# A change to a kernel

A Trainium2 kernel in raw Bass. Each change is traced through the code before it is run; then its result is given, and at the end why.

## The inputs

From the reference program:

~~~python
D_MODEL = 1024
BATCH = 1
SEQ = 2048
DEPTH = 1
DEC_BATCH = 8
DEC_SEQ = 16
PAST_LEN = 128
CHUNK = 64
Q_BLOCK = 128
RMS_EPS = 1e-6
ATTN_WIDTH = D_MODEL // 2
A_HEAD_DIM = 64
A_HEADS = ATTN_WIDTH // (2 * A_HEAD_DIM)
QK_A = A_HEADS * 2 * A_HEAD_DIM
REC_WIDTH = D_MODEL - ATTN_WIDTH
R_HEADS = 4
R_DV = REC_WIDTH // R_HEADS
R_DK = 128
FK_R = R_HEADS * R_DK
SPLITS = list(np.cumsum([QK_A, QK_A, ATTN_WIDTH, FK_R, FK_R, REC_WIDTH])[:].tolist())
IN_COLS = 2 * QK_A + ATTN_WIDTH + 2 * FK_R + 2 * REC_WIDTH
MIX_WIDTH = ATTN_WIDTH + REC_WIDTH
N_GROUPS = 4
EXPERTS_PER_GROUP = 8
N_EXPERTS = N_GROUPS * EXPERTS_PER_GROUP
TOP_K = 2
D_EXPERT = 512
ROW_BLOCK = 128
kernel_name = "hymba_diffattn_hgrn2_hmoe_stream"
F32 = jnp.float32
_drawn_inputs = setup_inputs
def setup_inputs(seed: int = 0) -> dict:
    key = jax.random.key(seed)
    ks = jax.random.split(key, 24)
    nrm = lambda k, s, sc: jax.random.normal(k, s, F32) * sc
    gain = lambda k, s: 1.0 + 0.02 * jax.random.normal(k, s, F32)
    return {
        "x_prompt": nrm(ks[0], (BATCH, SEQ, D_MODEL), 1.0),
        "x_sample": nrm(ks[1], (DEC_BATCH, DEC_SEQ, D_MODEL), 1.0),
        "cache_k": nrm(ks[2], (DEPTH, DEC_BATCH, PAST_LEN, A_HEADS, 2 * A_HEAD_DIM), 1.0),
        "cache_v": nrm(ks[3], (DEPTH, DEC_BATCH, PAST_LEN, A_HEADS, 2 * A_HEAD_DIM), 1.0),
        "state_rec": nrm(ks[4], (DEPTH, DEC_BATCH, R_HEADS, R_DK, R_DV), 0.5),
        "w_in": nrm(ks[5], (DEPTH, D_MODEL, IN_COLS), D_MODEL ** -0.5),
        "lam_q1": nrm(ks[6], (DEPTH, A_HEAD_DIM), 0.1),
        "lam_k1": nrm(ks[7], (DEPTH, A_HEAD_DIM), 0.1),
        "lam_q2": nrm(ks[8], (DEPTH, A_HEAD_DIM), 0.1),
        "lam_k2": nrm(ks[9], (DEPTH, A_HEAD_DIM), 0.1),
        "subln_w": gain(ks[10], (DEPTH, 2 * A_HEAD_DIM)),
        "lb_param": nrm(ks[11], (DEPTH + 1, FK_R), 0.5),
        "gnorm_w": gain(ks[12], (DEPTH, R_DV)),
        "w_out": nrm(ks[13], (DEPTH, MIX_WIDTH, D_MODEL), MIX_WIDTH ** -0.5),
        "norm1_w": gain(ks[14], (DEPTH, D_MODEL)),
        "norm2_w": gain(ks[15], (DEPTH, D_MODEL)),
        "w_group": nrm(ks[16], (DEPTH, D_MODEL, N_GROUPS), D_MODEL ** -0.5),
        "w_router": nrm(ks[17], (DEPTH, D_MODEL, N_EXPERTS), D_MODEL ** -0.5),
        "w_e_gate": nrm(ks[18], (DEPTH, N_EXPERTS, D_MODEL, D_EXPERT), D_MODEL ** -0.5),
        "w_e_up": nrm(ks[19], (DEPTH, N_EXPERTS, D_MODEL, D_EXPERT), D_MODEL ** -0.5),
        "w_e_down": nrm(ks[20], (DEPTH, N_EXPERTS, D_EXPERT, D_MODEL), D_EXPERT ** -0.5),
        "final_w": gain(ks[21], (D_MODEL,)),
    }
def setup_inputs(seed=0):
    import zlib
    import numpy as np
    out = dict(_drawn_inputs(seed))
    spreads = {}
    factors = {'lam_k2': 6.252,
     'subln_w': 2.707,
     'gnorm_w': 12.038,
     'final_w': 7.493,
     'lam_q1': 3.599,
     'norm2_w': 4.285}
    for name, (base, spread) in spreads.items():
        noise = np.random.default_rng([zlib.crc32(name.encode()), seed]).standard_normal(out[name].shape)
        drawn = base * np.exp(spread * noise) if base else spread * noise
        out[name] = __import__('jax').numpy.asarray(drawn.astype(out[name].dtype))
    for name, factor in factors.items():
        out[name] = (out[name] * factor).astype(out[name].dtype)
    return out
~~~

## The kernel

This version passes the check below. Parts that the changes do not touch are left out, as marked.

~~~python
from contextlib import ExitStack
import concourse.bass as bass
from concourse import mybir
P = 128
D = 1024
DC = D // P
SEQ = 2048
NT = SEQ // P
TILES = NT + 1
HEADS = 4
HW = 512
EPS = 1e-6
N_GRP = 4
N_EXP = 32
LOGITS = N_GRP + N_EXP
D_EXP = 512
QUEUE = TILES * P
PAD_ROWS = P // 2
N_BLOCKS = 2 * TILES + N_EXP - 1
# ... lines 20 to 24 left out
I32 = mybir.dt.int32
# ... lines 26 to 30 left out
AX = mybir.AxisListType
# ... lines 32 to 35 left out
class Chain:
    def __init__(self, eng, sem):
        self.eng, self.sem, self.base, self.n = eng, sem, 0, 0
    def loop(self, i, per_iter):
        self.start, self.n = self.base + self.n, 0
        self.base = i * per_iter + self.start
# ... lines 42 to 44 left out
        self.base, self.n = self.start + trips * self.per_iter, 0
    def after(self, ins):
        ins.then_inc(self.sem, 1)
        self.n += 1
        self.eng.wait_ge(self.sem, self.base + self.n)
# ... lines 50 to 54 left out
    def sem(name):
        held.append(nc.alloc_semaphore(name))
        return held[-1]
# ... lines 58 to 61 left out
def wait(eng, sem, value):
    if not isinstance(value, int) or value > 0:
        eng.wait_ge(sem, value)
# ... lines 65 to 73 left out
def project(nc, dr, consts):
    ident = consts["ident"]
    with ExitStack() as ctx:
        sb = lambda n, s, d=F32: ctx.enter_context(nc.sbuf_tensor(n, s, d))
        ps = lambda n, s, d=F32: ctx.enter_context(nc.psum_tensor(n, s, d))
        sem = stage_semaphores(nc, ctx)
# ... lines 80 to 99 left out
        gate = sb("gate", [P, HW])
        gnrow = sb("gnorm_row", [P, P])
        diff = sb("level_decay", [P, 2, HW])
        X = sb("level_operand", [P, 2, HW])
# ... lines 104 to 120 left out
        lps = [ps(f"level_psum{s}", [P, HW]) for s in range(2)]
# ... lines 122 to 153 left out
        def _(sp):
# ... lines 155 to 159 left out
            sp.dma_start(n1[:, :], dr["norm1_w"].to_broadcast([P, D])).then_inc(row_in, 16)
# ... lines 161 to 209 left out
        def _(pool):
# ... lines 211 to 226 left out
            pool.affine_select(out=rowmask[:, :], in_=rowmask[:, :], compare_op=ALU.is_ge, fill=0.0, base=DEC - 1,
                               pattern=[[DEC, DEC_B]], channel_multiplier=-1).then_inc(masks_ok, 1)
# ... lines 229 to 251 left out
        def _(act):
            chain = Chain(act, act_step)
            act.sem_inc(z_act, 1)
            act.wait_ge(row_in, 64)
            act.wait_ge(consts["sem"], consts["n"])
# ... lines 257 to 290 left out
            def expg(t, u):
                act.wait_ge(z_dve, 4 * t + 5)
                wait(act, orow_ok, t)
                nc.scalar.activation(gate[:, :], gr[:, u, :], ACT.Exp, scale=-1.0).then_inc(eg_ok, 1)
# ... lines 295 to 351 left out
        def _(dve):
            chain = Chain(dve, dve_step)
            dve.sem_inc(z_dve, 1)
            tt, ts, stt = nc.vector.tensor_tensor, nc.vector.tensor_scalar, nc.vector.scalar_tensor_tensor
            dve.wait_ge(row_in, 64)
            dve.wait_ge(consts["sem"], consts["n"])
# ... lines 358 to 361 left out
            tt(oml[:, :], lbp[:, 1, :], lbp[:, 0, :], ALU.subtract).then_inc(lb_e, 1)
# ... lines 363 to 367 left out
            dve.sem_inc(s_ok, 1)
            def make_h(t):
                dve.wait_ge(rstd_ok, t + 1)
                wait(dve, hT_ps, t)
                stt(out=h[:, :], in0=x[:, :], scalar=st[:, 2:3], in1=n1[:, :], op0=ALU.mult, op1=ALU.mult).then_inc(h_ok, 1)
# ... lines 373 to 381 left out
            def forget(t, u):
# ... lines 383 to 389 left out
                ts(k[:, u, :], F[:, :], -1.0, 1.0, ALU.mult, ALU.add).then_inc(f_ok, 1)
            def silu_q(t, u):
# ... lines 392 to 394 left out
                tt(q[:, u, :], qraw[:, :], eq[:, :], ALU.mult).then_inc(qk_ok, 1)
            def scan(t, u):
# ... lines 397 to 399 left out
                nc.vector.tensor_tensor_scan(bcum[:, u, :], reset[:, :], F[:, :], 0.0, ALU.mult, ALU.add).then_inc(b_ok, 1)
            def decayed(t, u):
# ... lines 402 to 407 left out
                tt(kd[:, :], k[:, u, :], dl[:, :], ALU.mult).then_inc(qek_ok, 1)
            def operand(t, u, pos, m):
# ... lines 410 to 416 left out
                tt(v(X[:, s, :])[:, :, 1, :], v(q[:, u, :])[:, :, 1, :], v(diff[:, s, :])[:, :, 1, :], ALU.mult).then_inc(X_ok, 1)
            def merge(t, pos, m):
                dve.wait_ge(lv_ps, 8 * t + pos + 1)
                dve.sem_inc(merge_turn, 1)
# ... lines 421 to 611 left out
            pe.wait_ge(consts["sem"], consts["n"])
# ... lines 613 to 635 left out
def attend(nc, dr, consts):
    ident = consts["ident"]
# ... lines 638 to 646 left out
    def each_head(eng, step, chain=None, per_head=0):
# ... lines 648 to 658 left out
    with ExitStack() as ctx:
        sb = lambda n, s, d=F32: ctx.enter_context(nc.sbuf_tensor(n, s, d))
        ps = lambda n, s, d=F32: ctx.enter_context(nc.psum_tensor(n, s, d))
        sem = stage_semaphores(nc, ctx)
# ... lines 663 to 679 left out
        q_in, k_in, v_in = ([sem(f"att_{n}_loaded{g}") for g in range(4)] for n in "qkv")
# ... lines 681 to 687 left out
        fac_ok, w1_ok, stand = sem("factors_ready"), sem("second_map_weighed"), sem("p2_pool_stand")
# ... lines 689 to 691 left out
        def _(sp):
# ... lines 693 to 700 left out
            with sp.Fori(0, HEADS) as h:
                for i in range(NT):
                    sp.wait_ge(o_ok, h * NT + i + 1)
                    sp.dma_start(att[i][:, bass.ds(h * P, P)], o[:, i % 2, :]).then_inc(att_out[i % 2], 16)
                    sp.wait_ge(att_out[i % 2], (h * (NT // 2) + i // 2) * 16 + 16)
                    sp.sem_inc(o_free, 1)
        @block.gpsimd
        def _(pool):
            with pool.Fori(0, HEADS) as h:
                for i in range(NT):
                    pool.wait_ge(fac_ok, h * NT + i + 1)
                    for s in range(NSEG[i]):
                        k0, kw = seg_of(i)[s]
                        p1 = pr[:, i % 4, 1, k0 * P:(k0 + kw) * P]
                        pool.sem_inc(stand, 1)
                        pool.tensor_scalar(p1, p1, fac[:, i % 2, 1, s:s + 1], 1.0, ALU.mult, ALU.mult).then_inc(w1_ok, 1)
        @block.scalar
        def _(act):
            act.sem_inc(e_ok, 2)
            act.sem_inc(wt_sb, 2)
# ... lines 721 to 757 left out
        def _(dve):
            chain = Chain(dve, dve_step)
            tt, ts, stt = nc.vector.tensor_tensor, nc.vector.tensor_scalar, nc.vector.scalar_tensor_tensor
            red = nc.vector.tensor_reduce
            dve.sem_inc(o_free, 2)
            dve.wait_ge(lam_in, 64)
            chain.after(tt(lamv[:, 0:4:2, :], lamv[:, 0:4:2, :], lamv[:, 1:4:2, :], ALU.mult))
            red(lamd[:, 2:4], lamv[:, 0:4:2, :], AX.X, ALU.add).then_inc(lam_e, 1)
# ... lines 766 to 768 left out
            tt(coef[:, 1:2], lamd[:, 1:2], lamd[:, 0:1], ALU.subtract).then_inc(lam_e, 1)
# ... lines 770 to 779 left out
            def seg_max(h, i, s):
# ... lines 781 to 786 left out
                red(nmax[:, i % 2, :, s:s + 1], sp_[:, :, 0:kw * P], AX.X, ALU.max, negate=True).then_inc(m_ok, 1)
            def row_max(h, i):
                dve.wait_ge(m_ok, h * PER_HEAD + BASE[i] + NSEG[i])
                red(tot[:, i % 2, 0:2], nmax[:, i % 2, :, 0:NSEG[i]], AX.X, ALU.min).then_inc(nM_ok, 1)
# ... lines 791 to 801 left out
            def weigh(h, i, s):
# ... lines 803 to 806 left out
                stt(out=pr[:, r, 0, c], in0=pr[:, r, 0, c], scalar=fac[:, b, 0, s:s + 1], in1=pr[:, r, 1, c],
                    op0=ALU.mult, op1=ALU.add).then_inc(w_ok, 1)
# ... lines 809 to 813 left out
            def step(h, i):
                cur = NSEG[i] if i < NT else 0
                h1, i1, mid = tile_before(h, i, 1)
                h3, i3, done = tile_before(h, i, 3)
# ... lines 818 to 837 left out
        def _(pe):
            pe.sem_inc(pv, 2)
# ... lines 840 to 851 left out
            def turn(h, i, s):
# ... lines 853 to 860 left out
                if s == NSEG[i] - 1:
                    pe.wait_ge(tg_ps, n + 1)
                    pe.sem_inc(wt_tile, 1)
# ... lines 864 to 889 left out
def attend_sample(nc, dr, consts):
    ident = consts["ident"]
    scale = 64 ** -0.5
    WIN = P + DEC
    with ExitStack() as ctx:
        sb = lambda n, s, d=F32: ctx.enter_context(nc.sbuf_tensor(n, s, d))
        ps = lambda n, s, d=F32: ctx.enter_context(nc.psum_tensor(n, s, d))
        sem = stage_semaphores(nc, ctx)
# ... lines 898 to 935 left out
        def _(pool):
# ... lines 937 to 941 left out
            pool.affine_select(out=own, in_=own, compare_op=ALU.is_ge, fill=HIDDEN, base=DEC - 1,
                               pattern=[[DEC, DEC_B], [0, DEC]], channel_multiplier=-1).then_inc(hide_ok, 1)
# ... lines 944 to 956 left out
        def _(dve):
            chain = Chain(dve, step)
            tt, ts, stt = nc.vector.tensor_tensor, nc.vector.tensor_scalar, nc.vector.scalar_tensor_tensor
            red = nc.vector.tensor_reduce
            dve.wait_ge(lam_in, 64)
            chain.after(tt(lamv[:, 0:4:2, :], lamv[:, 0:4:2, :], lamv[:, 1:4:2, :], ALU.mult))
            red(lamd[:, 2:4], lamv[:, 0:4:2, :], AX.X, ALU.add).then_inc(lam_e, 1)
# ... lines 964 to 968 left out
            tt(coef[:, 1:2], lamd[:, 1:2], lamd[:, 0:1], ALU.subtract).then_inc(lam_e, 1)
# ... lines 970 to 973 left out
            for h in range(HEADS):
# ... lines 975 to 986 left out
                red(nM[:, :], s_sb[:, :, :], AX.X, ALU.max, negate=True).then_inc(m_ok, 1)
# ... lines 988 to 991 left out
                stt(out=s_sb[:, 0, :], in0=s_sb[:, 0, :], scalar=rz[:, 0:1], in1=s_sb[:, 1, :], op0=ALU.mult,
                    op1=ALU.add).then_inc(w_ok, 1)
# ... lines 994 to 1000 left out
        def _(pe):
            pe.wait_ge(kc_in, 16)
            for h in range(HEADS):
                hc = slice(h * P, (h + 1) * P)
                wait(pe, kT_ok, h)
                for b in range(DEC_B):
                    mm = pe.transpose(kps[:, b // 4, (b % 4) * P:(b % 4 + 1) * P], kc[:, b, hc], ident[:, :])
# ... lines 1008 to 1019 left out
                for b in range(2):
                    mm = pe.transpose(tps[:, b * P:(b + 1) * P], s_sb[:, 0, b * P:(b + 1) * P], ident[:, :])
                mm.then_inc(t_ps, 1)
                pe.wait_ge(t_ok, h + 1)
                pe.wait_ge(vc_in, 16)
                for b in range(DEC_B):
                    pe.matmul(ops[:, hc], ww[:, b * P:(b + 1) * P], vc[:, b, hc], start=(b == 0), stop=False)
                mm = pe.matmul(ops[:, hc], wn[:, :], vn[:, hc], start=False, stop=True)
# ... lines 1028 to 1034 stand in the diff
        ps = lambda n, s, d=F32: ctx.enter_context(nc.psum_tensor(n, s, d))
        sem = stage_semaphores(nc, ctx)
        wo = sb("w_out_sb", [P, DC, D])
        wr = sb("w_router_sb", [P, DC, LOGITS])
        n2 = sb("norm2_row", [P, D])
        sub = sb("subln_row", [P, P])
        m = sb("mix", [P, 2, D])
        x = sb("x_res", [P, 2, D])
        mT = sb("mix_T", [P, 2, DC, P])
        h = sb("h2", [P, 2, D])
        hT = sb("h2_T", [P, DC, P])
        junk = sb("square_out4", [P, D], BF16)
        ast = sb("att_stats", [P, 2, 12])
        st = sb("norm2_stats", [P, 4])
        zero = sb("zero_rows", [PAD_ROWS, D])
        glog = sb("group_logits", [P, 8])
        elog = sb("expert_logits", [P, N_EXP])
        elm = sb("masked_logits", [P, N_EXP])
# ... lines 1053 to 1056 left out
        oh = sb("one_hot", [P, 2, 2, N_EXP])
        both = sb("both_hot", [P, 2, N_EXP])
        place = sb("place", [P, N_EXP])
        hit = sb("hit", [P, 2, N_EXP])
        pos = sb("position", [P, 2])
        posi = sb("position_index", [P, 2, 2], U32)
        cnt = sb("expert_count", [P, N_EXP])
        slot = sb("slot_number", [P, TILES, 2], U32)
        init = sb("table_init", [109, 5, P], U32)
        e_of = sb("expert_row", [P, N_EXP])
        g_of = sb("group_row", [P, N_EXP])
        q_of = sb("queue_start_row", [P, N_EXP])
        tri = sb("earlier_tokens", [P, P])
        ones = sb("ones", [P, P])
        full = sb("entry_there", [P, N_EXP, TILES])
        rank = sb("entry_rank", [P, N_EXP * TILES])
        en_of = sb("entry_number", [P, N_EXP * TILES])
        ee_of = sb("entry_expert", [P, N_EXP, TILES])
        th_of = sb("entry_start", [P, TILES])
# ... lines 1076 to 1081 stand in the diff
        mps = ps("mix_T_psum", [P, 2, HW])
        yps = ps("y_psum", [P, 2, HW])
        hps = ps("h2_T_psum", [P, 2, HW])
        lps = ps("logit_psum", [P, HW])
        rps = ps("rank_psum", [P, 2, N_EXP])
        wo_in, rows_in = sem("w_out_loaded"), sem("stage4_rows_loaded")
# ... lines 1088 to 1097 left out
        stand, pool_stand = sem("dve_stand"), sem("pool_stand")
        blk_in, blk_ok, blk_ps = sem("block_rows_loaded"), sem("block_rows_as_floats"), sem("block_rows_in_psum")
        lst_ok, lst_ps, zero_ok = sem("list_ready"), sem("list_in_psum"), sem("zero_rows_ready")
# ... lines 1101 to 1104 left out
        def steps(eng, step, chain=None, per_step=0, last=NT):
            step(0, 0)
            step(1, 1)
            with eng.Fori(1, last // 2) as i:
# ... lines 1109 to 1119 left out
        def _(sp):
            sp.sem_inc(h_free, 2)
            def load_mix(t, u):
                wait(sp, mT_ps, t - 1)
                sp.dma_start(m[:, u, 0:HW], row(dr["att"], t)).then_inc(m_in[u], 16)
                sp.dma_start(m[:, u, HW:D], row(dr["rec"], t)).then_inc(m_in[u], 16)
# ... lines 1126 to 1129 left out
            def step(t, u):
                if isinstance(t, int) and t == 0:
# ... lines 1132 to 1135 left out
                    sp.dma_start(n2[:, :], dr["norm2_w"].to_broadcast([P, D])).then_inc(rows_in, 16)
# ... lines 1137 to 1143 left out
                if there(t - 1):
# ... lines 1145 to 1147 left out
                    sp.sem_inc(h_free, 1)
            with nc.allow_non_contiguous_dma(reason="router columns are short rows"):
                steps(sp, step, last=NT - 2)
# ... lines 1151 to 1154 left out
        def _(pool):
            chain = Chain(pool, pool_step)
            kw = dict(allow_small_or_imprecise_dtypes=True)
            chain.after(pool.iota(init[:, :, :], [[0, 5], [1, P]], base=2 * TILES * P, channel_multiplier=0))
            pool.dma_start(dr["table"].rearrange("(a b) r o -> a (b r o)", b=5), init[:, :, :].rearrange("a b r -> a (b r)")).then_inc(tab_out, 16)
            pool.iota(slot[:, :, :], [[2 * P, TILES], [1, 2]], base=0, channel_multiplier=2)
            pool.iota(e_of[:, :], [[1, N_EXP]], base=0, channel_multiplier=0, **kw)
            pool.iota(g_of[:, :], [[1, N_GRP], [0, N_EXP // N_GRP]], base=0, channel_multiplier=0, **kw)
            pool.iota(q_of[:, :], [[QUEUE, N_EXP]], base=0, channel_multiplier=0, **kw)
            pool.iota(en_of[:, :], [[1, N_EXP * TILES]], base=0, channel_multiplier=0, **kw)
# ... lines 1165 to 1170 stand in the diff
            pool.memset(zero[:, :], 0.0).then_inc(zero_ok, 1)
            pool.memset(ones[:, :], 1.0)
            chain.after(pool.memset(tri[:, :], 1.0))
            pool.affine_select(out=tri[:, :], in_=tri[:, :], compare_op=ALU.is_gt, fill=0.0, base=0,
                               pattern=[[1, P]], channel_multiplier=-1).then_inc(iota_ok, 1)
            pool.sem_inc(sc_free, 2)
            pool.wait_ge(tab_out, 16)
            def step(t, u):
                if there(t - 2):
                    pool.wait_ge(pos_ok, t)
                    pool.sem_inc(pool_stand, 1)
                    for c in range(2):
                        pool.indirect_dma_start(
                            out=dr["table"].rearrange("a r o -> (a r) o"),
                            out_offset=bass.IndirectOffsetOnAxis(ap=posi[:, u, c:c + 1], axis=0),
                            in_=slot_now[:, u, c:c + 1], in_offset=None).then_inc(sc_out, 16)
                    pool.wait_ge(sc_out, 32 * (t - 1))
                    pool.sem_inc(sc_free, 1)
            slot_now = posi[:, :, :]
            slot_now = keep["slot_now"]
            steps(pool, step)
            pool.wait_ge(lst_ok, 1)
            pool.indirect_dma_start(out=blk_rows[:, :], out_offset=None, in_=dr["table"].rearrange("a r o -> a (r o)"),
                                    in_offset=bass.IndirectOffsetOnAxis(ap=blk_at[:, :], axis=0)).then_inc(blk_in, 16)
        @block.scalar
        def _(act):
            chain = Chain(act, act_step)
            eps = consts["eps"][:, 0:1]
            def att_stats(t, u):
                act.wait_ge(m_in[u], 32 * (t // 2) + 32 if isinstance(t, int) else (t - u) * 16 + 32)
# ... lines 1201 to 1229 left out
            act.wait_ge(consts["sem"], consts["n"])
# ... lines 1231 to 1235 left out
        def _(dve):
            chain = Chain(dve, dve_step)
            tt, ts, stt = nc.vector.tensor_tensor, nc.vector.tensor_scalar, nc.vector.scalar_tensor_tensor
            red, cp = nc.vector.tensor_reduce, nc.vector.tensor_copy
# ... lines 1240 to 1251 left out
            def residual(t, u, half):
                c = slice(half * HW, (half + 1) * HW)
                dve.wait_ge(x_in[u], 16 * (t // 2) + 16 if isinstance(t, int) else (t - u) * 8 + 16)
                dve.wait_ge(y_ps, 2 * t + half + 1)
                tt(y[:, bass.ds(t, 1), c].rearrange("p o n -> p (o n)"), yps[:, half, :], x[:, u, c], ALU.add).then_inc(y_ok, 1)
            def copy_mT(t, u):
                dve.wait_ge(mT_ps, t + 1)
                cp(mT[:, u, 4:8, :].rearrange("p c t -> p (c t)"), mps[:, 1, :]).then_inc(mT_dve, 1)
            def route(t, u):
# ... lines 1261 to 1263 left out
                dve.sem_inc(stand, 1)
                chain.after(nc.vector.max(gtop[:, :], glog[:, :]))
                ts(rt[:, 0:1], gtop[:, 0:1], -1.0, None, ALU.mult).then_inc(gm_ok, 1)
# ... lines 1267 to 1272 left out
                dve.sem_inc(stand, 1)
                chain.after(nc.vector.max(etop[:, :], elm[:, :]))
                tt(rt[:, 2:3], etop[:, 1:2], etop[:, 0:1], ALU.subtract).then_inc(ev_ok, 1)
# ... lines 1276 to 1280 left out
                tt(both[:, u, :], oh[:, u, 0, :], oh[:, u, 1, :], ALU.add).then_inc(both_ok, 1)
            def gate(t):
# ... lines 1283 to 1288 left out
            def positions(t, u):
# ... lines 1290 to 1299 left out
                cp(slot_now[:, u, :], slot[:, bass.ds(t, 1), :].rearrange("p o c -> p (o c)")).then_inc(pos_ok, 1)
            slot_now = keep["slot_now"]
            def step(t, u):
# ... lines 1303 to 1310 left out
                if there(t - 2):
                    gate(t - 2)
                if there(t - 1):
                    dve.wait_ge(hT_ps, t)
                    cp(hT[:, 4:8, :].rearrange("p c t -> p (c t)"), hps[:, 1, :]).then_inc(hT_dve, 1)
# ... lines 1316 to 1323 left out
            dve.sem_inc(pos_ok, 1)
            chain.after(ts(sub[:, :], sub[:, :], 1.0 - LAM_INIT, None, ALU.mult))
            mix(0, 0)
            copy_mT(0, 0)
            steps(dve, step, chain, 19)
            chain.after(tt(full[:, :, :], cnt[:, :, None].to_broadcast([P, N_EXP, TILES]),
                           th_of[:, None, :].to_broadcast([P, N_EXP, TILES]), ALU.is_gt))
            fl = full[:, :, :].rearrange("p e j -> p (e j)")
# ... lines 1332 to 1337 stand in the diff
            chain.after(tt(one_row[:, :], rank[:, :], ee_of[:, :, :].rearrange("p e j -> p (e j)"), ALU.mult))
# ... lines 1339 to 1353 stand in the diff
            def turn_mix(t, u):
                pe.wait_ge(mix_ok, t + 1)
                wait(pe, mT_act, t)
                wait(pe, mT_dve, t)
                for c in range(DC):
                    mm = pe.transpose(mps[:, c // 4, (c % 4) * P:(c % 4 + 1) * P], m[:, u, c * P:(c + 1) * P], ident[:, :])
                mm.then_inc(mT_ps, 1)
            def project_out(t, u, half):
                pe.wait_ge(mT_act, t + 1)
                pe.wait_ge(mT_dve, t + 1)
                wait(pe, y_ok, 2 * t - 1 + half)
                if isinstance(t, int) and t == 0:
                    pe.wait_ge(wo_in, 16)
                for c in range(DC):
                    mm = pe.matmul(yps[:, half, :], mT[:, u, c, :], wo[:, c, half * HW:(half + 1) * HW],
                                   start=(c == 0), stop=(c == DC - 1))
                mm.then_inc(y_ps, 1)
            def turn_h(t, u):
# ... lines 1372 to 1374 left out
                for c in range(DC):
                    mm = pe.transpose(hps[:, c // 4, (c % 4) * P:(c % 4 + 1) * P], h[:, u, c * P:(c + 1) * P], ident[:, :])
                mm.then_inc(hT_ps, 1)
            def logits(t, u):
# ... lines 1379 to 1381 left out
                for c in range(DC):
                    mm = pe.matmul(lps[:, 0:LOGITS], hT[:, c, :], wr[:, c, :], start=(c == 0), stop=(c == DC - 1))
                mm.then_inc(lg_ps, 1)
            def ranks(t, u):
# ... lines 1386 to 1388 left out
                pe.matmul(rps[:, 1, :], ones[:, :], both[:, u, :], start=True, stop=True).then_inc(rk_ps, 1)
# ... lines 1390 to 1398 left out
                if there(t):
                    project_out(t, u, 1)
                if there(t - 1):
                    logits(t - 1, 1 - u)
            pe.wait_ge(rows_in, 64)
# ... lines 1404 to 1418 stand in the diff
        ps = lambda n, s, d=F32: ctx.enter_context(nc.psum_tensor(n, s, d))
        sem = stage_semaphores(nc, ctx)
        wg, wu = sb("w_gate_sb", [P, 2, DC, D_EXP]), sb("w_up_sb", [P, 2, DC, D_EXP])
        wd = sb("w_down_sb", [P, 2, FC, D])
        slots = sb("block_slots", [P, 2], U32)
        toks = sb("block_tokens", [P, 2], U32)
        xg = sb("block_rows", [P, 2, D])
        xT = sb("block_rows_T", [P, 2, DC, P])
        sg = sb("silu_gate", [P, D_EXP])
        a = sb("hidden", [P, D_EXP])
        aT = sb("hidden_T", [P, 2, FC, P])
        out = sb("block_out", [P, 2, D])
        xps = ps("block_rows_T_psum", [P, 2, HW])
# ... lines 1432 to 1438 stand in the diff
        a_ps, aT_ok, d_ps, d_act, d_dve = (sem("hidden_T_in_psum"), sem("hidden_T_ready"), sem("down_in_psum"),
                                           sem("out_half0"), sem("out_half1"))
        step_ = sem("p5_dve_step")
        stand = sem("p5_pool_stand")
        block = ctx.enter_context(nc.Block())
        MAXT = (N_BLOCKS - 1) // 2
        def load(eng, src, lo, hi):
            return eng.value_load(src, min_val=lo, max_val=hi)
        @block.sync
        def _(sp):
            n = load(sp, trips[0:1, 0:1], 1, MAXT)
# ... lines 1450 to 1475 stand in the diff
            col = lambda ap, b: ap[:, bass.ds(b, 1)]
            def gather(b, u):
                wait(pool, x_ps, b - 1)
                pool.tensor_copy(toks[:, u:u + 1], col(tok_all, b)).then_inc(tok_ok, 1)
                pool.wait_ge(tok_ok, b + 1)
                pool.sem_inc(stand, 1)
                pool.indirect_dma_start(out=xg[:, u, :], out_offset=None, in_=dr["h2"],
                                        in_offset=bass.IndirectOffsetOnAxis(ap=toks[:, u:u + 1], axis=0)).then_inc(x_in[u], 16)
            def scatter(b, u):
                wait(pool, o_out, 16 * b)
                pool.tensor_copy(slots[:, u:u + 1], col(slot_all, b)).then_inc(slot_ok, 1)
# ... lines 1487 to 1489 left out
                pool.sem_inc(stand, 1)
                pool.indirect_dma_start(out=dr["moe"], out_offset=bass.IndirectOffsetOnAxis(ap=slots[:, u:u + 1], axis=0),
# ... lines 1492 to 1498 left out
            with pool.Fori(1, n) as i:
# ... lines 1500 to 1507 left out
        def _(act):
            n = load(act, trips[0:1, 0:1], 1, MAXT)
            def copy_x(b, u):
                act.wait_ge(x_ps, b + 1)
                nc.scalar.copy(xT[:, u, 0:4, :].rearrange("p c t -> p (c t)"), xps[:, 0, :]).then_inc(x_act, 1)
            def gate(b):
                act.wait_ge(g_ps, b + 1)
                wait(act, a_ok, b)
                nc.scalar.activation(sg[:, :], gps[:, :], ACT.Exp, scale=-1.0).then_inc(eg_ok, 1)
            def copy_a(b, u):
                act.wait_ge(a_ps, b + 1)
                nc.scalar.copy(aT[:, u, :, :].rearrange("p c t -> p (c t)"), aps[:, :]).then_inc(aT_ok, 1)
            def copy_out(b, u):
                act.wait_ge(d_ps, b + 2)
                wait(act, o_out, 16 * b)
                nc.scalar.copy(out[:, u, 0:HW], dps[:, 0, :]).then_inc(d_act, 1)
            def blk(b, u):
                gate(b)
# ... lines 1526 to 1529 left out
            gate(0)
            copy_x(1, 1)
            copy_a(0, 0)
            blk(1, 1)
            blk(2, 0)
            with act.Fori(1, n) as i:
                blk(i * 2 + 1, 1)
                blk(i * 2 + 2, 0)
            copy_out(n * 2, 0)
        @block.vector
        def _(dve):
            chain = Chain(dve, step_)
            tt, ts, cp = nc.vector.tensor_tensor, nc.vector.tensor_scalar, nc.vector.tensor_copy
            n = load(dve, trips[0:1, 0:1], 1, MAXT)
            def copy_x(b, u):
                dve.wait_ge(x_ps, b + 1)
                cp(xT[:, u, 4:8, :].rearrange("p c t -> p (c t)"), xps[:, 1, :]).then_inc(x_dve, 1)
            def hidden(b):
                dve.wait_ge(eg_ok, b + 1)
# ... lines 1549 to 1555 stand in the diff
                dve.wait_ge(d_ps, b + 2)
                wait(dve, o_out, 16 * b)
                cp(out[:, u, HW:D], dps[:, 1, :]).then_inc(d_dve, 1)
            def blk(b, u):
                hidden(b)
                copy_out(b - 1, 1 - u)
# ... lines 1562 to 1565 left out
            blk(1, 1)
            blk(2, 0)
            with dve.Fori(1, n) as i:
                chain.loop(i - 1, 6)
                blk(i * 2 + 1, 1)
                blk(i * 2 + 2, 0)
            copy_out(n * 2, 0)
        @block.tensor
        def _(pe):
            n = load(pe, trips[0:1, 0:1], 1, MAXT)
            def turn_x(b, u):
                half = b // 2 if isinstance(b, int) else None
                pe.wait_ge(x_in[u], 16 * half + 16 if half is not None else (b - u) * 8 + 16)
                wait(pe, x_act, b)
                wait(pe, x_dve, b)
# ... lines 1581 to 1599 stand in the diff
                wait(pe, aT_ok, b)
                for c in range(FC):
                    mm = pe.transpose(aps[:, c * P:(c + 1) * P], a[:, c * P:(c + 1) * P], ident[:, :])
# ... lines 1603 to 1614 stand in the diff
                gate_up(b, u)
# ... lines 1616 to 1621 stand in the diff
            turn_x(1, 1)
            turn_a(0, 0)
            blk(1, 1)
            blk(2, 0)
            with pe.Fori(1, n) as i:
                blk(i * 2 + 1, 1)
                blk(i * 2 + 2, 0)
            down(n * 2, 0)
def finish(nc, dr, consts, keep):
    y, gates = keep["y"], keep["gates"]
    with ExitStack() as ctx:
        sb = lambda n, s, d=F32: ctx.enter_context(nc.sbuf_tensor(n, s, d))
        sem = stage_semaphores(nc, ctx)
        e = sb("expert_rows", [P, 4, 2, D])
        fw = sb("final_row", [P, D])
        o = sb("y_out", [P, 2, D])
        junk = sb("square_out6", [P, D], BF16)
# ... lines 1639 to 1646 left out
        def _(sp):
            def load(t):
                wait(sp, y_ok, t - 3)
                sp.dma_start(e[:, t % 4, :, :].rearrange("p c d -> p (c d)"), moe[t]).then_inc(e_in[t % 4], 16)
            sp.dma_start(fw[:, :], dr["final_w"].to_broadcast([P, D])).then_inc(fw_in, 16)
# ... lines 1652 to 1670 left out
        def _(dve):
            chain = Chain(dve, dve_step)
            stt = nc.vector.scalar_tensor_tensor
            dve.wait_ge(fw_in, 16)
            def add(t):
                dve.wait_ge(e_in[t % 4], 16 * (t // 4) + 16)
                chain.after(stt(out=y[:, t, :], in0=e[:, t % 4, 0, :], scalar=gates[:, t, 0:1], in1=y[:, t, :], op0=ALU.mult, op1=ALU.add))
                stt(out=y[:, t, :], in0=e[:, t % 4, 1, :], scalar=gates[:, t, 1:2], in1=y[:, t, :], op0=ALU.mult, op1=ALU.add).then_inc(y_ok, 1)
            add(0)
            for t in range(TILES):
                if t + 1 < TILES:
                    add(t + 1)
                dve.wait_ge(r_ok, t + 1)
                wait(dve, o_out[t % 2], 16 * (t // 2))
                stt(out=o[:, t % 2, :], in0=y[:, t, :], scalar=st[:, t, 2:3], in1=fw[:, :], op0=ALU.mult, op1=ALU.mult).then_inc(o_ok, 1)
def make_consts(nc, ctx):
    sb = lambda n, s, d=F32: ctx.enter_context(nc.sbuf_tensor(n, s, d))
    sem = lambda n: ctx.enter_context(nc.semaphore(n))
    c = {"ident": sb("ident", [P, P]), "eps": sb("eps_col", [P, 1])}
    c["sem"] = sem("consts_ready")
    c["zeroed"] = sem("consts_zeroed")
    with nc.Block() as block:
        @block.gpsimd
        def _(g):
            g.memset(c["ident"][:, :], 0.0).then_inc(c["zeroed"], 1)
            g.memset(c["eps"][:, :], EPS).then_inc(c["sem"], 1)
            g.wait_ge(c["zeroed"], 1)
            g.affine_select(out=c["ident"][:, :], in_=c["ident"][:, :], compare_op=ALU.not_equal, fill=1.0,
                            base=0, pattern=[[-1, P]], channel_multiplier=1).then_inc(c["sem"], 1)
    c["n"] = 2
    return c
def build(nc, dr):
# ... lines 1703 to 1705 left out
    dr["table"] = nc.dram_tensor("scratch_table", [N_EXP * TILES + 1, P, 1], U32, kind="Internal").ap()
    dr["h2"] = nc.dram_tensor("scratch_h2", [TILES * P + PAD_ROWS, D], F32, kind="Internal").ap()
    dr["moe"] = nc.dram_tensor("scratch_moe", [2 * (TILES * P + PAD_ROWS), D], F32, kind="Internal").ap()
    with ExitStack() as ctx:
        consts = make_consts(nc, ctx)
        project(nc, dr, consts)
# ... lines 1712 to 1720 stand in the diff
_INS = ['x_prompt', 'x_sample', 'cache_k', 'cache_v', 'state_rec', 'w_in', 'lam_q1', 'lam_k1', 'lam_q2', 'lam_k2',
        'subln_w', 'lb_param', 'gnorm_w', 'w_out', 'norm1_w', 'norm2_w', 'w_group', 'w_router', 'w_e_gate', 'w_e_up',
        'w_e_down', 'final_w']
_OUTS = [('y_prompt', (1, 2048, 1024)), ('y_sample', (8, 16, 1024)), ('k_prompt', (1, 1, 2048, 4, 128)),
         ('v_prompt', (1, 1, 2048, 4, 128)), ('state_prompt', (1, 1, 4, 128, 128)), ('k_sample', (1, 8, 16, 4, 128)),
# ... lines 1726 to 1744 left out
~~~

## The check

Each version is built for the chip and then run in the instruction-level simulator with its race detector on. The run must end, and the outputs must be finite and agree with the reference within bounds. A version can fail by a data race, a semaphore race, a deadlock, NaN or inf, wrong values, a read of memory that it has not written, or a refusal by the build. The simulator fills memory that was never written with NaN and refuses most reads of bytes that still belong to an earlier tile. The race detector takes semaphore waits and drains, with what follows from them, as order. Queue order serves between TensorE's matmuls and transposes, except in the row-tile case below; on another engine it does not order a compute instruction's write after an earlier compute instruction's read, whatever the distance. It also counts as data races, when nothing orders them, two engines on one PSUM bank and 32-partition quadrant, reads included; two matmuls from different row tiles of one tiling mode into one bank and quadrant; and two Pool instructions in which different Q7 cores both read or both write the same 16 partitions, the cores being counted from each operand's start partition. A wait on an engine's compute instruction covers its earlier compute instructions. Most reads of SBUF or PSUM bytes last written under another tensor's name are refused, padding included.

## Change 1, to the kernel above

~~~diff
--- before.py
+++ after.py
@@ -1028,7 +1028,7 @@
                 mm.then_inc(o_ps, 1)
 def mix_and_route(nc, dr, consts, keep):
     ident = consts["ident"]
-    y, gates, work, trips = keep["y"], keep["gates"], keep["work"], keep["trips"]
+    y, gates, trips, last_run = keep["y"], keep["gates"], keep["trips"], keep["last_run"]
     slot_all, tok_all = keep["slot_all"], keep["tok_all"]
     with ExitStack() as ctx:
         sb = lambda n, s, d=F32: ctx.enter_context(nc.sbuf_tensor(n, s, d))
@@ -1076,6 +1076,11 @@
         one_row = sb("one_row", [P, N_EXP * TILES])
         me = sb("list_place", [P, 1])
         lst = sb("block_list", [P, 4])
+        run_rank = sb("run_rank", [P, N_EXP])
+        run_hit = sb("run_hit", [P, N_EXP])
+        run_row = sb("run_row", [P, N_EXP])
+        lists = sb("run_lists", [P, 4])
+        half = sb("half_run", [P, 1], I32)
         blk_at = sb("block_queue_row", [P, 1], U32)
         blk_rows = sb("block_queue_rows", [P, P], U32)
         blk = sb("block_queue_floats", [P, P])
@@ -1165,6 +1170,7 @@
             pool.iota(ee_of[:, :, :], [[1, N_EXP], [0, TILES]], base=0, channel_multiplier=0, **kw)
             pool.iota(th_of[:, :], [[P, TILES]], base=0, channel_multiplier=0, **kw)
             pool.iota(me[:, :], [[0, 1]], base=1, channel_multiplier=1, **kw)
+            pool.iota(keep["run_slot"][:, :], [[0, P // 2], [-1, 2]], base=1, channel_multiplier=0)
             pool.memset(one_row[:, :], 1.0)
             pool.memset(cnt[:, :], 0.0)
             pool.memset(glog[:, :], 4 * HIDDEN)
@@ -1332,6 +1338,15 @@
             chain.after(nc.vector.tensor_tensor_scan(rank[:, :], one_row[:, :], fl, 0.0, ALU.mult, ALU.add))
             chain.after(cp(lst[:, 2:3], rank[:, N_EXP * TILES - 1:N_EXP * TILES]))
             chain.after(tt(rank[:, :], rank[:, :], fl, ALU.mult))
+            there0 = full[:, :, 0]
+            chain.after(nc.vector.tensor_tensor_scan(run_rank[:, :], ones[:, 0:N_EXP], there0, 0.0, ALU.mult, ALU.add))
+            ts(last_run[:, :], run_rank[0:1, N_EXP - 1:N_EXP], -1.0, None, ALU.add)
+            chain.after(tt(run_hit[:, :], run_rank[:, :], there0, ALU.mult))
+            chain.after(ts(run_hit[:, :], run_hit[:, :], me[:, 0:1], None, ALU.is_equal))
+            chain.after(tt(run_row[:, :], run_hit[:, :], e_of[:, :], ALU.mult))
+            chain.after(red(lists[:, 0:1], run_row[:, :], AX.X, ALU.add))
+            chain.after(tt(run_row[:, :], run_hit[:, :], rank[:, :].rearrange("p (e j) -> p e j", j=TILES)[:, :, 0], ALU.mult))
+            chain.after(red(lists[:, 1:2], run_row[:, :], AX.X, ALU.add))
             chain.after(ts(rank[:, :], rank[:, :], me[:, 0:1], None, ALU.is_equal))
             chain.after(tt(one_row[:, :], rank[:, :], en_of[:, :], ALU.mult))
             chain.after(red(lst[:, 0:1], one_row[:, :], AX.X, ALU.add))
@@ -1339,15 +1354,24 @@
             chain.after(red(lst[:, 1:2], one_row[:, :], AX.X, ALU.add))
             chain.after(ts(lst[:, 3:4], me[:, :], lst[:, 2:3], float(N_EXP * TILES), ALU.is_gt, ALU.mult))
             chain.after(tt(lst[:, 0:1], lst[:, 0:1], lst[:, 3:4], ALU.add))
-            chain.after(ts(lst[:, 2:3], lst[:, 2:3], 0.5, -0.25, ALU.mult, ALU.add))
             cp(blk_at[:, :], lst[:, 0:1]).then_inc(lst_ok, 1)
+            chain.after(tt(lst[:, 1:2], lst[:, 1:2], lst[:, 3:4], ALU.add))
+            ts(trips[:, :], lst[0:1, 2:3], 0.5, -0.25, ALU.mult, ALU.add)
+            chain.after(ts(run_hit[:, :], e_of[:, :], lst[:, 1:2], None, ALU.is_le))
+            chain.after(tt(run_hit[:, :], run_hit[:, :], there0, ALU.mult))
+            chain.after(red(lists[:, 2:3], run_hit[:, :], AX.X, ALU.add))
+            chain.after(ts(half[:, :], lists[:, 2:3], 0.5, -0.25, ALU.mult, ALU.add))
+            chain.after(cp(lst[:, 3:4], half[:, :]))
+            stt(out=lists[:, 3:4], in0=lst[:, 3:4], scalar=-2.0, in1=lists[:, 2:3], op0=ALU.mult, op1=ALU.add).then_inc(lst_ok, 1)
             dve.wait_ge(lst_ps, 1)
-            cp(work[:, :], lps[0:1, 0:P])
-            chain.after(cp(trips[:, :], lps[0:1, P:P + 1]))
+            cp(keep["run_expert"][:, :], lps[0:1, 0:P])
+            cp(keep["run_before"][:, 1:P], lps[0:1, P:2 * P - 1])
+            cp(keep["block_run"][:, :], lps[0:1, 2 * P:3 * P])
+            cp(keep["block_slot"][:, :], lps[0:1, 3 * P:4 * P])
             dve.wait_ge(blk_in, 16)
             cp(blk[:, :], blk_rows[:, :]).then_inc(blk_ok, 1)
             dve.wait_ge(blk_ps, 1)
-            chain.after(cp(slot_all[:, :], lps[:, 2 * P:3 * P]))
+            chain.after(cp(slot_all[:, :], yps[:, 0, 0:P]))
             ts(tok_all[:, :], slot_all[:, :], 0.5, -0.25, ALU.mult, ALU.add)
         @block.tensor
         def _(pe):
@@ -1404,15 +1428,15 @@
             pe.wait_ge(iota_ok, 1)
             turn_mix(0, 0)
             steps(pe, step)
-            pe.wait_ge(lst_ok, 1)
-            for c in range(2):
-                mm = pe.matmul(lps[0:1, c * P:(c + 1) * P], lst[:, c + 1:c + 2], ident[:, :], start=True, stop=True)
+            pe.wait_ge(lst_ok, 2)
+            for c in range(4):
+                mm = pe.matmul(lps[0:1, c * P:(c + 1) * P], lists[:, c:c + 1], ident[:, :], start=True, stop=True)
             mm.then_inc(lst_ps, 1)
             pe.wait_ge(blk_ok, 1)
-            pe.transpose(lps[:, 2 * P:3 * P], blk[:, :], ident[:, :]).then_inc(blk_ps, 1)
+            pe.transpose(yps[:, 0, 0:P], blk[:, :], ident[:, :]).then_inc(blk_ps, 1)
 def experts(nc, dr, consts, keep):
     ident = consts["ident"]
-    work, trips, slot_all, tok_all = keep["work"], keep["trips"], keep["slot_all"], keep["tok_all"]
+    trips, slot_all, tok_all = keep["trips"], keep["slot_all"], keep["tok_all"]
     FC = D_EXP // P
     with ExitStack() as ctx:
         sb = lambda n, s, d=F32: ctx.enter_context(nc.sbuf_tensor(n, s, d))
@@ -1432,7 +1456,8 @@
         gps, ups = ps("gate_psum", [P, D_EXP]), ps("up_psum", [P, D_EXP])
         aps = ps("hidden_T_psum", [P, HW])
         dps = ps("down_psum", [P, 2, HW])
-        g_in, u_in, d_in = ([sem(f"w_{n}_loaded{u}") for u in range(2)] for n in ("gate", "up", "down"))
+        g_in, u_in, d_in = (sem(f"w_{n}_loaded") for n in ("gate", "up", "down"))
+        g_run, u_run, d_run = (sem(f"w_{n}_of_run") for n in ("gate", "up", "down"))
         slot_ok, x_in, o_out = sem("slots_ready"), [sem(f"rows_gathered{u}") for u in range(2)], sem("rows_scattered")
         tok_ok, x_ps, x_act, x_dve = sem("tokens_ready"), sem("rows_T_in_psum"), sem("rows_T_half0"), sem("rows_T_half1")
         g_ps, u_ps, eg_ok, a_ok = sem("gate_in_psum"), sem("up_in_psum"), sem("gate_exp_ready"), sem("hidden_ready")
@@ -1450,26 +1475,38 @@
             wgv = dr["w_e_gate"].rearrange("l e (c p) f -> (l e) p c f", p=P)
             wuv = dr["w_e_up"].rearrange("l e (c p) f -> (l e) p c f", p=P)
             wdv = dr["w_e_down"].rearrange("l e (c p) d -> (l e) p c d", p=P)
-            def gate_up(b, u):
-                e = load(sp, work[0:1, bass.ds(b, 1)], 0, N_EXP - 1)
-                wait(sp, u_ps, b - 1)
-                for v, w, arrived in ((wgv, wg, g_in), (wuv, wu, u_in)):
-                    sp.dma_start(w[:, u, :, :], v[bass.ds(e, 1)].rearrange("o p c n -> (o p) c n")).then_inc(arrived[u], 16)
-            def down(b, u):
-                e = load(sp, work[0:1, bass.ds(b, 1)], 0, N_EXP - 1)
-                wait(sp, d_ps, b)
-                sp.dma_start(wd[:, u, :, :], wdv[bass.ds(e, 1)].rearrange("o p c n -> (o p) c n")).then_inc(d_in[u], 16)
-            gate_up(0, 0)
-            down(0, 0)
-            gate_up(1, 1)
-            down(1, 1)
-            gate_up(2, 0)
-            with sp.Fori(1, n) as i:
-                down(i * 2, 0)
-                gate_up(i * 2 + 1, 1)
-                down(i * 2 + 1, 1)
-                gate_up(i * 2 + 2, 0)
-            down(n * 2, 0)
+            def fetch(r, e, parts):
+                slot = load(sp, keep["run_slot"][0:1, bass.ds(r, 1)], 0, 1)
+                for v, w, arrived in parts:
+                    sp.dma_start(w[:, bass.ds(slot, 1), :, :].rearrange("p o c n -> p (o c) n"),
+                                 v[bass.ds(e, 1)].rearrange("o p c n -> (o p) c n")).then_inc(arrived, 16)
+            def gate_up(r):
+                e = load(sp, keep["run_expert"][0:1, bass.ds(r, 1)], 0, N_EXP - 1)
+                if not isinstance(r, int) or r > 0:
+                    sp.wait_ge(u_ps, load(sp, keep["run_before"][0:1, bass.ds(r, 1)], 1, N_BLOCKS))
+                fetch(r, e, ((wgv, wg, g_in), (wuv, wu, u_in)))
+            def down(r):
+                e = load(sp, keep["run_expert"][0:1, bass.ds(r, 1)], 0, N_EXP - 1)
+                if not isinstance(r, int) or r > 0:
+                    sp.wait_ge(d_ps, load(sp, keep["run_before"][0:1, bass.ds(r, 1)], 1, N_BLOCKS))
+                fetch(r, e, ((wdv, wd, d_in),))
+            def arrived(r, *pairs):
+                for loaded, of_run in pairs:
+                    sp.wait_ge(loaded, r * 16 + 16)
+                    sp.sem_inc(of_run, 1)
+            last = load(sp, keep["last_run"][0:1, 0:1], 1, N_EXP - 1)
+            gate_up(0)
+            gate_up(1)
+            down(0)
+            arrived(0, (g_in, g_run), (u_in, u_run), (d_in, d_run))
+            arrived(1, (g_in, g_run), (u_in, u_run))
+            with sp.Fori(2, last + 1) as r:
+                gate_up(r)
+                down(r - 1)
+                arrived(r - 1, (d_in, d_run))
+                arrived(r, (g_in, g_run), (u_in, u_run))
+            down(last)
+            arrived(last, (d_in, d_run))
         @block.gpsimd
         def _(pool):
             n = load(pool, trips[0:1, 0:1], 1, MAXT)
@@ -1549,7 +1586,7 @@
                 chain.after(ts(sg[:, :], sg[:, :], 1.0, None, ALU.add))
                 chain.after(nc.vector.reciprocal(sg[:, :], sg[:, :]))
                 chain.after(tt(sg[:, :], gps[:, :], sg[:, :], ALU.mult))
-                dve.wait_ge(u_ps, b + 1)
+                dve.wait_ge(u_ps, b + 2)
                 wait(dve, a_ps, b)
                 tt(a[:, :], ups[:, :], sg[:, :], ALU.mult).then_inc(a_ok, 1)
             def copy_out(b, u):
@@ -1581,19 +1618,23 @@
                 for c in range(DC):
                     mm = pe.transpose(xps[:, c // 4, (c % 4) * P:(c % 4 + 1) * P], xg[:, u, c * P:(c + 1) * P], ident[:, :])
                 mm.then_inc(x_ps, 1)
-            def in_count(b, u):
-                return 16 * (b // 2) + 16 if isinstance(b, int) else (b - u) * 8 + 16
+            def run_of(b):
+                return (load(pe, keep["block_run"][0:1, bass.ds(b, 1)], 1, N_EXP),
+                        load(pe, keep["block_slot"][0:1, bass.ds(b, 1)], 0, 1))
+            def part(w, slot, c, cols=slice(None)):
+                return w[:, bass.ds(slot, 1), c, cols].rearrange("p o n -> p (o n)")
             def gate_up(b, u):
                 pe.wait_ge(x_act, b + 1)
                 pe.wait_ge(x_dve, b + 1)
                 wait(pe, a_ok, b)
-                pe.wait_ge(g_in[u], in_count(b, u))
+                run, slot = run_of(b)
+                pe.wait_ge(g_run, run)
                 for c in range(DC):
-                    mm = pe.matmul(gps[:, :], xT[:, u, c, :], wg[:, u, c, :], start=(c == 0), stop=(c == DC - 1))
+                    mm = pe.matmul(gps[:, :], xT[:, u, c, :], part(wg, slot, c), start=(c == 0), stop=(c == DC - 1))
                 mm.then_inc(g_ps, 1)
-                pe.wait_ge(u_in[u], in_count(b, u))
+                pe.wait_ge(u_run, run)
                 for c in range(DC):
-                    mm = pe.matmul(ups[:, :], xT[:, u, c, :], wu[:, u, c, :], start=(c == 0), stop=(c == DC - 1))
+                    mm = pe.matmul(ups[:, :], xT[:, u, c, :], part(wu, slot, c), start=(c == 0), stop=(c == DC - 1))
                 mm.then_inc(u_ps, 1)
             def turn_a(b, u):
                 pe.wait_ge(a_ok, b + 1)
@@ -1603,12 +1644,13 @@
                 mm.then_inc(a_ps, 1)
             def down(b, u):
                 pe.wait_ge(aT_ok, b + 1)
-                pe.wait_ge(d_in[u], in_count(b, u))
+                run, slot = run_of(b)
+                pe.wait_ge(d_run, run)
                 wait(pe, d_act, b)
                 wait(pe, d_dve, b)
                 for half in range(2):
                     for c in range(FC):
-                        mm = pe.matmul(dps[:, half, :], aT[:, u, c, :], wd[:, u, c, half * HW:(half + 1) * HW],
+                        mm = pe.matmul(dps[:, half, :], aT[:, u, c, :], part(wd, slot, c, slice(half * HW, (half + 1) * HW)),
                                        start=(c == 0), stop=(c == FC - 1))
                 mm.then_inc(d_ps, 1)
             def blk(b, u):
@@ -1616,6 +1658,7 @@
                 down(b - 1, 1 - u)
                 turn_x(b + 1, 1 - u)
                 turn_a(b, u)
+            pe.sem_inc(u_ps, 1)
             pe.sem_inc(d_ps, 1)
             turn_x(0, 0)
             gate_up(0, 0)
@@ -1712,9 +1755,11 @@
         attend(nc, dr, consts)
         attend_sample(nc, dr, consts)
         sb = lambda n, s, d=F32: ctx.enter_context(nc.sbuf_tensor(n, s, d))
-        keep = {"y": sb("y_rows", [P, TILES, D]), "gates": sb("gates", [P, TILES, 2]), "work": sb("work_list", [1, P], I32),
+        keep = {"y": sb("y_rows", [P, TILES, D]), "gates": sb("gates", [P, TILES, 2]), "last_run": sb("last_run", [1, 1], I32),
                 "slot_all": sb("block_slots_all", [P, P], U32), "tok_all": sb("block_tokens_all", [P, P], U32),
                 "trips": sb("loop_trips", [1, 1], I32), "slot_now": sb("slot_now", [P, 2, 2], U32)}
+        for name in ("run_slot", "run_expert", "run_before", "block_run", "block_slot"):
+            keep[name] = sb(name, [1, P], I32)
         mix_and_route(nc, dr, consts, keep)
         experts(nc, dr, consts, keep)
         finish(nc, dr, consts, keep)
~~~

### Trace

1. The hunks in order.
- H1: in `mix_and_route`, `work` leaves `keep` and `last_run` enters.
- H2: SBUF tensors `run_rank`, `run_hit`, `run_row`, `lists` and `half` are added.
- H3: a Pool iota writes `run_slot`.
- H4: DVE builds `run_rank`, `last_run` and `lists[:, 0:2]`.
- H5: DVE writes `trips` directly, then `lists[:, 2:4]`. `lst_ok` now reaches 2. Four copies leave `lps`, and the block transpose is read from `yps`.
- H6: PE makes four one-row matmuls into `lps` and transposes into `yps[:, 0, 0:P]`.
- H7: `g_in`, `u_in`, `d_in` become one semaphore each instead of two. `g_run`, `u_run`, `d_run` are new.
- H8: SP fetches weights per run of one expert, in slots taken from `run_slot`.
- H9: DVE waits `u_ps` at `b + 2`.
- H10, H11: PE takes run and slot from registers and waits on `*_run`.
- H12: `pe.sem_inc(u_ps, 1)`.
- H13: `keep` gets five [1, 128] int32 tensors and `last_run`.

2. H2 and H13, space in the experts stage. `wg`, `wu`, `wd` take 32768 bytes each, 98304 in all. `xg`, `xT` and `out` take 8192 each, `aT` 4096, `sg` and `a` 2048 each, which brings 131072. `y` adds 69632. The slot and token tables, ident and gates add about 1.7 KiB, and the run rows add 2560. The total is near 205000, against about 212992 usable. It fits.

3. H3, do the slots agree? The iota gives 1, 0, 1, 0, so run r (from 0) has slot 1 when r is even. The block side uses k, the 1-based run: `half` = k·0.5 − 0.25 as int32, and slot = k − 2·half. With rounding to nearest, k = 1 gives half 0, slot 1; k = 2 gives 0.75, half 1, slot 0; k = 3 gives half 1, slot 1. Would truncation break this? `ts(tok_all..., 0.5, -0.25, ...)` already needs slot number 2 (0.75) to become token 1, so the conversion rounds. Both sides agree.

4. H4, order and values. `full` is ordered by its chain. `there0 = full[:, :, 0]` is 1 for every expert with a token. The scan `ones*state + there0` numbers the experts in use. `ones` is written by Pool ahead of the `iota_ok` increment; PE waits `iota_ok` before its steps, and DVE reads counts derived from PE's rank matmuls, so the order carries through. `last_run` = runs − 1. `run_rank` is not rewritten after that unwaited read. Partition p of `lists[:, 0]` gets run p's expert, and `lists[:, 1]` gets its first block number, 1-based, since `rank` at j = 0 still holds entry numbers there. `rank` is overwritten by `is_equal` only after the chained read. This closes.

5. H5. `lst[:, 1:2]` gains 544 on rows past the list, so every expert passes `is_le` and a padding block gets the last run and its slot. That stays within `1..N_EXP` and 0..1. `blk_at` is read by Pool after `lst_ok >= 1`, which the `cp` meets, and column 0 is not written again. `lst[:, 3:4]` is overwritten only after its chained readers. `trips` = T·0.5 − 0.25 rounded equals floor(T/2), as before. All operands are SBUF starting at partition 0.

6. H5 and H6, PSUM. Four outputs of 128 columns fill `lps`, 512 fp32, exactly one bank. Each has start and stop; the Trainium skill on PSUM says `first_mm` clears bits and not data, so earlier columns survive. PE's transpose into `yps` follows `blk_ok`, which DVE posts after its last `residual`. The transpose writes another bank than `lps`. `run_before[:, 1:P]` leaves element 0 unwritten, and both loads of it are guarded by `r > 0`. This closes.

7. H8, slot reuse. With F the 0-based first block of a run, `run_before[r]` is F(r−1) + 1. `u_ps` starts at 1 through H12, so passing that wait means blocks 0..F(r−1)−1 have finished up-projection, including all of run r−2, which shares the slot. `d_ps` has its own starting 1. DVE's `u_ps` wait of `b + 2` fits the shift. For r = 1 the value is 1, met by `sem_inc` alone.

8. Deadlock? SP in iteration r waits for gates below F(r−1), which need `g_run` up to r−1, posted in iteration r−2. The downs between them reach block F(r−1)−2 and need `d_run` r−1, posted in iteration r−1. `down(r - 1)` needs downs below F(r−2), which lie behind gate F(r−2), needing `g_run` r−1, also available. With one-block runs (F = 0, 1, 2): gate_up(2) needs `u_ps` 2, met after block 0; down(1) needs `d_ps` 1. The last `down(last)` waits similarly. No cycle appears.

9. H7 with H8: what does `arrived(0, ...)` prove? The order of issue on SP is:
- `gate_up(0)`: one DMA into slot 1 of `wg` adding 16 to `g_in`, one into `wu` adding 16 to `u_in`.
- `gate_up(1)`: waits `u_ps >= 1`, which PE posts before any matmul, then issues a second DMA adding 16 to the same `g_in` and one to the same `u_in`.
- `down(0)`: one DMA adding 16 to `d_in`.
- `arrived(0, ...)`: `sp.wait_ge(loaded, r * 16 + 16)`, that is `g_in >= 16`.

No wait on `g_in` stands between the two gate fetches, so both are in flight when the value 16 is awaited. Possible increments are 32.

10. Could queue order save it? Both are issued from SP. The Trainium skill's DMA page says completion is not FIFO per issuing engine, that up to 16 engines each post their own +1, and that two DMAs in flight sharing one semaphore let a wait for the first pass on increments of the second; it asks for one semaphore per in-flight slot. Here 16 can consist of, say, 12 engines of run 0 and 4 of run 1. The same holds for `u_in >= 16`. PE would then pass `g_run >= 1` and multiply with slot 1 partly unwritten. The removed pair `g_in[u]` gave each slot its own semaphore, and that separation is lost.

11. Later trips. In iteration r = 2, `g_in` was already awaited at 32 by `arrived(1, ...)`, so gate_up(2) is the only one outstanding and 48 is exact. `d_in`: down(0) is awaited at 16 before down(1) is issued, and each later down is awaited in its iteration. Only the prologue overlaps, but it runs on every execution.

12. H10, H11. `part` slices the slot dynamically, giving [128, 512] operands; `bass.ds` in operands is already used for `y`. Loads lie in range for b up to 64, below 128. The `of_run` increments come only from SP, one at a time. This closes.

13. Weighing. Routing values, slots, reuse waits and PSUM close. The prologue's `g_in >= 16` and `u_in >= 16`, with two loads outstanding on each semaphore, are waits that different increments can meet. The data race on `wg` slot 1 follows from it; the semaphore finding is the more direct one and is there on every schedule. The forecast is a failure as a semaphore race at SP's first `arrived`.

Verdict before the run: it fails with a semaphore race (chance of passing: 8 in 100).

### Result

The version failed with a semaphore race.

~~~text
SemaphoreRace: SP (I-9098) waits for semaphore $102 w_gate_loaded >= 16, which can be met by SP (I-9022) (incremented it to 16) and also by SP (I-9064) (incremented it to 32): on hardware the wait may pass after either.
~~~

## Trying a fix

Steps 9 and 10 found this: semaphore $102 `w_gate_loaded` is awaited at 16 while I-9022 (to 16) and I-9064 (to 32) are both outstanding. `w_up_loaded` has the same slip. `gate_up(1)` must follow `arrived(0, ...)`, which mends both and matches the loop.

~~~diff
--- before.py
+++ after.py
@@ -1497,7 +1497,7 @@
             last = load(sp, keep["last_run"][0:1, 0:1], 1, N_EXP - 1)
             gate_up(0)
-            gate_up(1)
             down(0)
             arrived(0, (g_in, g_run), (u_in, u_run), (d_in, d_run))
+            gate_up(1)
             arrived(1, (g_in, g_run), (u_in, u_run))
             with sp.Fori(2, last + 1) as r:
~~~

Each of `g_in` and `u_in` then has one fetch outstanding at every wait: 16 is awaited before the fetch that leads to 32. Counts and space do not change. `arrived(0, ...)` waits on loads alone and `gate_up(1)` on the initial `pe.sem_inc(u_ps, 1)`, so no cycle arises. The remaining risk is a fault that the first one hid, in slot reuse through register-valued waits or in the dynamic slot operands. Chance of passing: 85 in 100.

The patched version passed the check.

The pass confirms that the move clears the semaphore race, for `w_up_loaded` too; the patched version was not run on a chip. It cures the fault but adds more order than needed: `gate_up(1)` now also waits for `d_in`, giving up its overlap with `down(0)`. It follows that the try's "must follow `arrived(0, ...)`" is too strong: with the shared `g_in` and `u_in` awaited at 16, it is enough that those two waits stand before `gate_up(1)`, and with a semaphore per slot not even those are needed. "matches the loop" holds for `g_in` and `u_in` alone: the loop issues `gate_up(r)` before `down(r - 1)`.

## Why change 1 failed

An increment that a wait did not count is safe when it is ordered after the wait, or after the increments that the wait counted; the second fetch had neither order. Before the change, a slot of `wg` or `wu` was refilled on its own semaphore only after PE had awaited it and `u_ps` showed it used. A chip could be harmed: PE could multiply with a slot not fully landed.

The trace in hindsight. Steps 9 to 11 decided it, and they hold.

Step 8 has a false detail: "the downs between them reach block F(r−1)−2". `blk` runs `gate_up(b, u)` before `down(b - 1, 1 - u)`, so the last down ahead of gate F(r−1)−1 is block F(r−1)−3. The bound used was stricter than needed, and the absence of a cycle stands.

The patched version's pass supports, for the simulator and these inputs, what the trace concluded on rounding, slot agreement, register-indexed operands and deadlock. The data race on `wg` that step 13 expected to follow was never reported by a run.

To carry over. When per-slot DMA semaphores are merged into one count, list at every wait, the prologue included, which loads on that semaphore are not ordered after the wait. Each of them must be counted by the wait or be ordered after the increments that the wait counts; otherwise its increments can meet the wait in place of the counted ones.
